# A change to a kernel

A Trainium2 kernel in raw Bass. Each change is traced through the code before it is run; then its result is given, and at the end why.

## The inputs

From the reference program:

~~~python
D_MODEL = 1024
BATCH = 1
SEQ = 256
DEPTH = 2
GRID_W = 64
CTX_LEN = 256
HEAD_DIM = 64
N_HEADS_TOTAL = D_MODEL // HEAD_DIM
A_HEADS = N_HEADS_TOTAL // 2
A_KV_HEADS = A_HEADS // 4
A_REP = A_HEADS // A_KV_HEADS
B_HEADS = N_HEADS_TOTAL // 4
C_HEADS = N_HEADS_TOTAL // 4
DIFF_DIM = HEAD_DIM // 2
WIN_H_MAX = 8
WIN_W = 16
Q_BLOCK = 128
FFN_DIM = ((8 * D_MODEL // 3 + 127) // 128) * 128
ROPE_THETA = 10000.0
EPS = 1e-6
IN_SIZES = (A_HEADS * HEAD_DIM, A_KV_HEADS * HEAD_DIM, A_KV_HEADS * HEAD_DIM,
            B_HEADS * HEAD_DIM, B_HEADS * HEAD_DIM, B_HEADS * HEAD_DIM,
            C_HEADS * HEAD_DIM, C_HEADS * HEAD_DIM, C_HEADS * HEAD_DIM)
IN_COLS = A_HEADS * HEAD_DIM + 2 * A_KV_HEADS * HEAD_DIM + 3 * B_HEADS * HEAD_DIM + 3 * C_HEADS * HEAD_DIM
N_META = 16
BLOCK = 128
N_PAD = BLOCK - N_META
FOX_HEADS = 8
FOX_HEAD_DIM = D_MODEL // 16
FOX_WIDTH = FOX_HEADS * FOX_HEAD_DIM
GLA_HEADS = 4
GLA_WIDTH = D_MODEL // 2
GLA_DK = GLA_DV // 2
def setup_inputs(seed=0):
    out = dict(first_inputs(seed))
    for name, value in second_inputs(seed + 1).items():
        if name != "x":
            out[name + "_2"] = value
    return out
def setup_inputs(seed=0):
    import zlib
    import numpy as np
    out = dict(_drawn_inputs(seed))
    spreads = {}
    factors = {'g_norm1': 8.0,
     'gq_a': 8.0,
     'gk_a': 8.0,
     'gq_b': 8.0,
     'gk_b': 8.0,
     'rpb_b': 8.0,
     'gq_c': 8.0,
     'gk_c': 8.0,
     'lambda_q1': 6.446,
     'lambda_k1': 5.477,
     'lambda_q2': 5.983,
     'lambda_k2': 3.208,
     'g_subln': 22.815,
     'g_norm2': 5.505,
     'conv_b': 5.971,
     'g_gla_out_2': 95.966,
     'g_post_ffn1_2': 24.032,
     'g_pre_ffn2_2': 22.549,
     'g_post_ffn2_2': 45.577,
     'w_alpha_up_2': 4.149,
     'b_alpha_2': 8.0,
     'b_f_2': 64.0,
     'g_pre_ffn1_2': 8.0,
     'g_pre_mix_2': 8.0,
     'g_post_mix_2': 26.657}
    for name, (base, spread) in spreads.items():
        noise = np.random.default_rng([zlib.crc32(name.encode()), seed]).standard_normal(out[name].shape)
        drawn = base * np.exp(spread * noise) if base else spread * noise
        out[name] = __import__('jax').numpy.asarray(drawn.astype(out[name].dtype))
    for name, factor in factors.items():
        out[name] = (out[name] * factor).astype(out[name].dtype)
    return out
~~~

## The kernel

This version passes the check below. Parts that the changes do not touch are left out, as marked.

~~~python
import math
from contextlib import ExitStack
import numpy as np
import concourse.bass as bass
from concourse import mybir
F32 = mybir.dt.float32
F32R = mybir.dt.float32r
I32 = mybir.dt.int32
ALU = mybir.AluOpType
ACT = mybir.ActivationFunctionType
AX = mybir.AxisListType
P = 128
D = 1024
KT = D // P
FT = 22
TX = 256
TC = 256
T1 = TX + TC
NMETA = 16
# ... lines 20 to 23 left out
CH = KT * P
ADA_RING = 8
# ... lines 26 to 30 left out
NADA = 6 * KT
ADA_FIRST = 2 * KT
EARLY = 3
RAW_AT = 8
SUM_OUT, SUM_UP = (2, 3, 5, 6), 20
# ... lines 36 to 48 left out
def vector_rows():
    at, n = {("c", 0): 0, ("c_ctx", 0): 8}, 16
    for rows in (_ROWS1, _ROWS2):
# ... lines 52 to 60 left out
def first_chunk(j):
    return KT * (j % 2) + j // 2
# ... lines 63 to 86 left out
def plan():
    spec = []
    for l in range(2):
        spec += [(f"k{l}", ("w_qk", l, 8), 5, 5), (f"q{l}", ("w_qk", l, 0), 8, 8),
                 (f"v{l}", ("w_v", l), 5, 5), (f"out{l}", ("w_out", l), 8, 8), (f"up{l}", ("w_up", l), 44, 44),
                 (f"down{l}", ("w_down", l), 24, 8)]
# ... lines 93 to 103 left out
def groups(st):
# ... lines 105 to 110 left out
def build_program(nc, io):
# ... lines 112 to 114 left out
    with ctx:
        top = [0]
        def sb(name, shape, dtype=F32, at=None):
            size = 4 * int(np.prod(shape[1:]))
            size = -(-size // 32) * 32
            if at is None:
                at = top[0]
                top[0] += size
            return nc.alloc_sbuf_tensor_at(name, [P] + list(shape[1:]), dtype, offset=base + at)
# ... lines 124 to 130 left out
        raw = sb("raw", [P, RING, CH])
        wh = sb("wh", [P, RING, CH], F32R)
        wl = sb("wl", [P, RING, CH], F32R)
        ident = sb("ident", [P, P])
        ones = sb("ones", [P, P])
        cols = sb("cols", [P, n_rows])
        eps_col = sb("eps_col", [P, 1])
        mod = sb("mod", [P, NADA, 2])
# ... lines 139 to 145 stand in the diff
        hinv = sb("hinv", [P, 4, 2])
        arena = top[0]
        actH = sb("actH", [P, FT, T1], F32R)
        actL = sb("actL", [P, FT, T1], F32R)
# ... lines 150 to 168 left out
        weights_a = sb("weights_a", [P, 2, CH])
        assert top[0] == ffn_top
        weights_b = nc.alloc_sbuf_tensor_at("weights_b", [P, 2, CH], F32, offset=base + h_at)
        products_b = nc.alloc_sbuf_tensor_at("products_b", [P, 2, 512], F32, offset=base + h_at + 8 * CH)
# ... lines 173 to 187 left out
        ada_rest = nc.alloc_sbuf_tensor_at("ada_rest", [P, 2, CH], F32, offset=base + top[0])
        ada_raw = nc.alloc_sbuf_tensor_at("ada_raw", [P, ADA_RING, CH], F32, offset=base + arena + 4 * KT * T1)
        assert arena + 4 * (KT * T1 + ADA_RING * CH) <= probs_at
        probsT = sb("probsT", [P, 2, 2, T1])
        qkH = sb("qkH", [P, 13, T1], F32R)
        pair_top = top[0]
        top[0] = probs_at
        hln = sb("hln", [P, 2, T1])
# ... lines 196 to 202 stand in the diff
        shared_top = first_top
        top[0] = shared_top
        c_wide = sb("c_wide", [P, 2, 512])
        c_sums = sb("c_sums", [P, 2, 2 * NADA])
# ... lines 207 to 255 left out
        sp = sb("sp", [P, 3, 2, T2])
# ... lines 257 to 263 left out
        ps = ctx.enter_context(nc.psum_tensor("ps", [P, 8, BANK], F32))
# ... lines 265 to 267 left out
        ada_loaded = [sem(f"ada_loaded{s}") for s in range(ADA_RING)]
        ada_rest_loaded = [sem(f"ada_rest_loaded{s}") for s in range(2)]
        weights_loaded = [sem(f"weights_loaded{slot}") for slot in range(2)]
# ... lines 271 to 275 left out
        ada_used = sem("ada_used")
        ada_row_ready = sem("ada_row_ready")
        ada_turned = sem("ada_turned")
# ... lines 279 to 284 left out
        x_loaded = [sem(f"x_loaded{half}") for half in range(2)]
# ... lines 286 to 309 left out
        hh_ready = sem("hh_ready")
        h_ready = sem("h_ready")
# ... lines 312 to 406 left out
        norms = {}
# ... lines 408 to 412 left out
        before = None
# ... lines 414 to 422 left out
        order = sorted(norms.values(), key=lambda n: n.idx)
# ... lines 424 to 437 left out
        class PairStep:
            def __init__(self, l, n, idx, qt, m, ends):
# ... lines 440 to 449 left out
                for c in range(2):
# ... lines 451 to 464 left out
                    self.k.append([h[r0:r0 + n, self.k0:self.k0 + self.nk] for h in keys])
# ... lines 466 to 510 left out
        def ada_hook(h):
            return ADA_FIRST + 2 * h, ADA_FIRST + 2 * h + 1
        def roped_by(l, i):
            return N_ROPE * l + ropes_before[i] + 1
        S = stages
        pair0 = {"up0": 0, "up1": FT, "up1_0": 2 * FT, "up2_0": 3 * FT, "up1_1": 4 * FT, "up2_1": 5 * FT}
        X_WRITES = {"out0": 0, "down0": 1, "out1": 2, "down1": 3}
        y_tiles = {"down1_0": 0, "out_0": 8, "down2_0": 16, "down1_1": 24, "out_1": 32, "down2_1": 40}
        def presplit(st, s, first):
            return isinstance(s.j, int) and st.n0 + s.j < first.n0 + 2
# ... lines 521 to 527 stand in the diff
            sp.dma_start(rows_in[:], io["rows"].rearrange("(g p) c -> p g c", p=P)).then_inc(rows_loaded, 16)
            for j in range(ADA_FIRST):
                if j >= ADA_RING:
                    sp.wait_ge(ada_used, j - ADA_RING + 1)
                if j == RAW_AT:
# ... lines 533 to 539 stand in the diff
                down = st.name.startswith("down")
                for s in steps(sp, st.n, 12 if down else RING):
                    if st.n0 == 0 and s.j < EARLY:
                        continue
                    slot = (st.n0 + s.k) % RING
                    sp.wait_ge(l_split, st.n0 + s.j + 1)
                    if down:
                        part = s.k % 3
                        size = DOWN_PARTS[part] * P
                        src = w[bass.ds(s.over(0, 3), 1), :, part * CH:part * CH + size].rearrange("o p c -> (o p) c")
                    else:
                        size = CH
                        src = w[bass.ds(s.j + first, 1)].rearrange("o p c -> (o p) c")
                    sp.dma_start(raw[:, slot, 0:size], src).then_inc(raw_loaded[slot], 16)
            out = io["out"].rearrange("(k p) t -> p k t", p=P)
            for q in range(4):
                sp.wait_ge(last_pair, q + 1)
                sp.dma_start(out[:, 2 * q:2 * q + 2], xT[:, 2 * q:2 * q + 2, X0:T1]).then_inc(out_done, 16)
            sp.wait_ge(out_done, 64)
        @block.gpsimd
        def _(pool):
            pool.dma_start(ident[:], io["ident"]).then_inc(tables_loaded, 16)
            for half in range(2):
                ks = slice(KT // 2 * half, KT // 2 * (half + 1))
                for dst, name in ((xT[:, ks, X0:T1], "xT"), (xT[:, ks, 0:TC], "ctxT")):
                    pool.dma_start(dst, io[name].rearrange("(k p) t -> p k t", p=P)[:, ks]).then_inc(x_loaded[half], 16)
            for l in range(2):
# ... lines 567 to 571 left out
                def attention_tables():
                    pool.dma_start(band[:], io["band"]).then_inc(attn_tables, 16)
                    for qt in range(2):
                        for r in range(2):
                            first = 3 - (2 * qt + r)
                            pool.dma_start(bias_b[64 * r:64 * r + 64, qt].rearrange("p h (k c) -> p h k c", c=64),
                                           io["rpb"][l, :, :, first:first + 4, :]).then_inc(attn_tables, 16)
                if l == 0:
                    pool.wait_ge(ada_used, ADA_FIRST)
                else:
                    pool.wait_ge(h_ready, 8 * (2 * l + 1))
                pool.dma_start(blocks[:], io["blocks"]).then_inc(head_tables, 16)
                pool.dma_start(rope[:], io["rope"]).then_inc(head_tables, 16)
                if l == 0:
                    for j in range(ADA_FIRST, NADA):
                        if j >= ADA_FIRST + 2:
                            pool.wait_ge(ada_used, j - 1)
                        pool.dma_start(ada_rest[:, j % 2, :], io["w_ada"][0, j]).then_inc(ada_rest_loaded[j % 2], 16)
                        if j == ADA_FIRST + 7:
                            attention_tables()
                        if j == ADA_FIRST + 13:
# ... lines 593 to 603 left out
                if l == 0:
                    pool.wait_ge(pair_pv, PAIR_STEPS[0])
                    for j in range(2):
                        pool.dma_start(weights_a[:, j, :], io["w_ada"][1, j]).then_inc(weights_loaded[j], 16)
                    for j in range(2, NADA):
# ... lines 609 to 613 left out
                        pool.dma_start(weights[:, j % 2, :], io["w_ada"][1, j]).then_inc(weights_loaded[j % 2], 16)
            pool.wait_ge(h_ready, 24)
            pool.dma_start(xT[:, :, X2:X0], io["metaT"].rearrange("(k p) t -> p k t", p=P)).then_inc(meta_loaded, 16)
            for l in range(2):
# ... lines 618 to 621 left out
                pool.wait_ge(x_tile, 8 * post_before[norms["post_ffn1", l].idx] + 8)
# ... lines 623 to 630 left out
        def _(pe):
# ... lines 632 to 635 left out
            def tile_w(slot, t):
                return wh[:, slot, t * P:(t + 1) * P], wl[:, slot, t * P:(t + 1) * P]
            def first_group(st, high, low, base, src=(hH, hL), lo=0, T=T2, ks=range(KT)):
                tiles = [((st.n0 + c) % RING, (st.g0 + c) % 4) for c in range(GROUP)]
                for c, (slot, bank) in enumerate(tiles):
                    pe.wait_ge(l_split, RING + st.n0 + c + 1)
                    pe.wait_ge(bank_free[bank], (st.g0 + c) // 4 + 1)
                for k in ks:
                    pe.wait_ge(high, base + k + 1)
                    for slot, bank in tiles:
                        w_h, w_l = tile_w(slot, k)
                        pe.matmul(ps[:, bank, lo:T], w_h, src[0][:, k, lo:T], start=k == 0, stop=False)
                        pe.matmul(ps[:, bank, lo:T], w_l, src[0][:, k, lo:T], start=False, stop=False)
                    pe.wait_ge(low, base + k + 1)
                    for slot, bank in tiles:
                        last = pe.matmul(ps[:, bank, lo:T], tile_w(slot, k)[0], src[1][:, k, lo:T], start=False, stop=k == KT - 1)
                        if k == KT - 1:
                            last.then_inc(chunk_used, 1)
            def feature_major(st, T, src=(hH, hL), peel=0, after=None, skip=0, mid=None, lo=0, latest=None):
                for s in steps(pe, st.n, RING, peel=max(peel, skip > 0)):
                    if isinstance(s.j, int) and s.j < skip:
                        continue
                    slot, bank = (st.n0 + s.k) % RING, (st.g0 + s.k) % 4
# ... lines 659 to 661 left out
                    order = [k for k in range(KT) if k not in first] + sorted(first)
                    for k in order:
                        for ready, count in first.get(k, ()):
                            pe.wait_ge(ready, count)
                        last = product(ps[:, bank, lo:T], *tile_w(slot, k), src[0][:, k, lo:T], src[1][:, k, lo:T],
                                       k == order[0], k == order[-1])
# ... lines 668 to 672 left out
            def token_major(st, tiles, hook):
                for i, (j, w) in enumerate(groups(st)):
                    slot, banks = (st.n0 + j) % RING, [(st.g0 + j + i) % 4 for i in range(w)]
# ... lines 676 to 678 left out
                    for t, t0 in enumerate(tiles):
                        out = ps[:, banks[t // 2 if w == 2 else 0], (t % (4 // w)) * w * P:(t % (4 // w) + 1) * w * P]
                        for k in range(KT):
                            b_h, b_l = wh[:, slot:slot + w, k * P:(k + 1) * P], wl[:, slot:slot + w, k * P:(k + 1) * P]
                            last = product(out, hH[:, k, t0:t0 + P], hL[:, k, t0:t0 + P], b_h, b_l, k == 0, k == KT - 1)
# ... lines 684 to 700 stand in the diff
                pe.wait_ge(c_turn_ready, 1)
                for v in range(2):
                    for j in range(4):
                        last = pe.transpose(ps[:, 4 + 2 * v, j * P:(j + 1) * P], c_turn[:, v, j, :], ident[:])
                    last.then_inc(c_turned, 1)
            def fold_sums():
                pe.wait_ge(fold_ready, 1)
                pe.wait_ge(c_summed, 2 * NADA)
                for g in range(2):
                    last = pe.matmul(ps[64 * g:64 * g + 64, 7, 0:2 * NADA], fold[:], c_sums[:, g, :], start=True, stop=True)
                last.then_inc(ada_turned, 1)
            def down(st, T, src, p0, lo=0):
                for s in steps(pe, st.n, 12):
                    slot, bank, part = (st.n0 + s.k) % RING, (st.g0 + s.k // 3) % 4, s.k % 3
# ... lines 715 to 717 left out
                    for k in range(DOWN_PARTS[part]):
# ... lines 719 to 721 left out
                        last = product(ps[:, bank, lo:T], *tile_w(slot, k), src[0][:, kk, lo:T], src[1][:, kk, lo:T],
                                       kk == 0, kk == FT - 1)
                    last.then_inc(chunk_used, 1)
            def norm(n):
                pe.wait_ge(sq_added, (KT - 2) * (n.idx + 1))
                pe.matmul(ps[:, 5, 0:n.T], ones[:], n.nrstd[:, 0, 0:n.T], start=True, stop=False)
                pe.wait_ge(sq_ready, 8 * n.idx + 8)
                pe.matmul(ps[:, 5, 0:n.T], ones[:], n.nsq[:, 1, 0:n.T], start=False, stop=True).then_inc(ss_ready, 1)
# ... lines 730 to 734 left out
            def pair_attention(l):
                def scores(st):
# ... lines 737 to 744 left out
                    if st.bias:
                        for c in range(2):
                            last = pe.matmul(ps[:, b + c, 0:TX], ident[:], st.bias[c], start=False, stop=True,
                                             skip_group_check=True)
                    last.then_inc(pair_s, 1)
                def turn(st):
# ... lines 751 to 754 left out
                    for c in range(2):
                        for k0 in range(0, st.nk, P):
                            last = pe.transpose(ps[:, 4 + c, k0:k0 + P], probs[:, st.g % 4, c, k0:k0 + P], ident[:])
                    last.then_inc(pair_pt, 1)
                def values(st):
# ... lines 760 to 767 left out
                    for kt in range(st.nk // P):
                        for c in range(2):
                            last = pe.matmul(ps[64 * c:64 * c + 64, st.bank, st.qt * P:(st.qt + 1) * P],
                                             v_tok[:, st.k0 // P + kt, st.v[c]:st.v[c] + 64],
# ... lines 772 to 801 left out
            for g in range(n_rows // P):
                last = pe.transpose(ps[:, g // 4, (g % 4) * P:(g % 4 + 1) * P], rows_in[:, g, :], ident[:])
# ... lines 804 to 808 left out
            for l in range(2):
                tq = T1 if l == 0 else TX
                n = norms["n1", l]
                if l == 1:
                    norm(n)
                else:
                    pe.wait_ge(silu_c_ready, 1)
                    for j in range(ADA_FIRST):
                        g, slot = j // 4, j % ADA_RING
# ... lines 818 to 846 stand in the diff
                    if i == 0:
                        pe.wait_ge(head_tables, 32 * (l + 1))
                    pe.wait_ge(head_sq, N_HEADT * l + i + 1)
                    if i > l:
# ... lines 851 to 872 left out
                if l == 1:
                    first_group(S["k1"], hh_ready, h_ready, 8 * split_before[n.idx], T=T1)
                rest_ada(0)
                for i in range(GROUP, N_HEADT):
                    st, s, bank, (_, _, _, _, T) = head_chunk(l, i)
                    slot = (st.n0 + s.j) % RING
                    pe.wait_ge(l_split, RING + st.n0 + s.j + 1)
                    pe.wait_ge(bank_free[bank], (st.g0 + s.j) // 4 + 1)
                    for k in range(KT):
                        last = product(ps[:, bank, 0:T], *tile_w(slot, k), hH[:, k, 0:T], hL[:, k, 0:T], k == 0, k == KT - 1)
# ... lines 883 to 885 left out
                    for t in SUMS[i][1:]:
                        head_sums(t)
                    for t in TURNS.get(i, ()):
                        rotated(t)
# ... lines 890 to 898 stand in the diff
                pe.wait_ge(swap_ready, 64 * (l + 1))
                pe.wait_ge(bias_ready, l + 1)
                next(attention, None)
                pe.wait_ge(pair_l, 6 * l + 5)
                pe.wait_ge(diff_l, 2 * (l + 1))
                feature_major(S[f"out{l}"], tq, peel=1, after=None if l else widen, latest={PAIRS[-1]: ((pair_l, 6 * (l + 1)),)})
                n = norms["n2", l]
                norm(n)
                first_group(S[f"up{l}"], hh_ready, h_ready, 8 * split_before[n.idx], T=tq)
# ... lines 908 to 911 left out
            def mix(l):
                st, n = S[f"mix_{l}"], norms["pre_mix", l]
                def dense(ci):
                    kind, di = ORDER[ci]
                    slot = (st.n0 + ci) % RING
                    pe.wait_ge(l_split, RING + st.n0 + ci + 1)
                    if kind != "dense":
                        out_tiles(kind, di, slot)
# ... lines 920 to 926 left out
                    for k in range(KT):
                        last = product(ps[:, bank, lo:T2], *tile_w(slot, k), hH[:, k, lo:T2], hL[:, k, lo:T2], k == 0, k == KT - 1)
# ... lines 929 to 931 left out
                def out_tiles(kind, j, slot):
                    high, low = (foxHL[:, 0:4], foxHL[:, 4:8]) if kind == "fox" else (glaH[:], glaL[:])
                    pe.wait_ge(*((fox_l, 4 * (l + 1)) if kind == "fox" else (gla_l, l + 1)))
                    for o in range(2):
# ... lines 936 to 940 left out
                        for k in range(4):
                            last = product(ps[:, 2 + t % 4, lo:T2], *tile_w(slot, 4 * o + k), high[:, k, lo:], low[:, k, lo:],
# ... lines 943 to 991 left out
                def pairwise(lhs, rhs):
                    for h in range(4):
                        p0, t = (h % 2) * 64, h // 2
                        for c in (1, 2):
                            c0, j = TILES2[c][0], 2 * (c - 1) + t
# ... lines 997 to 1006 left out
                def cross():
                    pe.wait_ge(xlev_ready, 8 * l + 1)
                    pe.wait_ge(lev_read, 8 * l + 1)
                    for h in range(4):
                        p0, t = (h % 2) * 64, h // 2
                        k0 = edge[p0:p0 + 64, 0, t, 0:NMETA]
# ... lines 1013 to 1017 left out
                def gla_values(h):
                    half, t, hs = h % 2, h // 2, slice(h * P, (h + 1) * P)
# ... lines 1020 to 1101 left out
        def _(act):
            links = [0]
            def link(ins):
                links[0] += 1
                ins.then_inc(act_chain, 1)
                act.wait_ge(act_chain, links[0])
            def split(st, s, ahead=AHEAD):
# ... lines 1109 to 1111 left out
                slot = (base + s.k) % RING
                act.wait_ge(raw_loaded[slot], s.over(base, RING) * 16 + 16)
                act.wait_ge(chunk_used, base + s.j + 1)
                act.activation(wh[:, slot, :], raw[:, slot, :], ACT.Copy).then_inc(h_split, 1)
# ... lines 1116 to 1121 left out
            def modulated(n):
                base = 8 * split_before[n.idx]
                for k in range(KT):
                    act.wait_ge(t_ready, base + k + 1)
                    for t0, tn, c, _, _ in segments(n):
                        ins = act.activation(hH[:, k, t0:t0 + tn], n.nh32[:, k, t0:t0 + tn], ACT.Identity,
                                             bias=mod[:, (24 if n.which else 0) + k, c:c + 1])
                    ins.then_inc(hh_ready, 1)
            def root(n):
                act.wait_ge(ss_ready, n.idx + 1)
                act.activation(n.rstd, ps[:, 5, n.lo:n.T], ACT.Ln, bias=eps_col[:]).then_inc(ln_ready, 1)
                act.wait_ge(ln_ready, n.idx + 1)
                act.activation(n.rstd, n.rstd, ACT.Exp, scale=-0.5).then_inc(root_ready, 1)
            def gained(n, k):
                act.activation(hH[:, k, n.lo:T2], xs(k, n.lo), ACT.Copy, scale=col(n.which, n.layer, k)).then_inc(hh_ready, 1)
# ... lines 1137 to 1146 left out
            def exps(st):
# ... lines 1148 to 1150 left out
                for c in range(2):
                    last = act.activation(probs[:, st.g % 4, c, 0:st.nk], ps[:, st.scores + c, 0:st.nk], ACT.Exp,
                                          bias=hmax[:, st.g % 2, c:c + 1], accum_out=hsum[:, st.g % 4, c:c + 1])
                last.then_inc(pair_exp, 1)
            def pair_attention(l):
# ... lines 1156 to 1175 left out
                for i in range(n + 7):
                    if 3 <= i < n + 3:
                        copy_even(run[i - 3])
                    if 7 <= i < n + 7 and run[i - 7].last and run[i - 7].diff:
                        st = run[i - 7]
                        act.wait_ge(diff_ms, 2 * l + st.idx + 1)
                        act.activation(crs, ps[:, st.bank, 0:tq], ACT.Ln, bias=eps_col[:]).then_inc(diff_ln, 1)
# ... lines 1183 to 1213 left out
            def values_to_sbuf(st, dst, tiles, after):
                for which, (j, w) in enumerate(groups(st)):
# ... lines 1216 to 1218 left out
                    for i in range(w):
                        bank, t0, tn = (st.g0 + j + i) % 4, i * 2, min(4 // w, tiles - i * 2)
# ... lines 1221 to 1224 left out
            def mix(l):
# ... lines 1226 to 1235 left out
                for ci in range(MIX):
# ... lines 1237 to 1275 left out
                    if 0 <= h < 4 and odd:
# ... lines 1277 to 1279 left out
                        act.activation(grs[:, lo:], ps[:, 7, lo:T2], ACT.Ln, bias=eps_col[:]).then_inc(gla_ln, 1)
                        act.wait_ge(gla_ln, 4 * l + h + 1)
                        act.activation(grs[:, lo:], grs[:, lo:], ACT.Exp, scale=-0.5).then_inc(gla_rs, 1)
                    if ci == Z_AT + 1:
# ... lines 1284 to 1295 left out
                        act.activation(z2[:, 1], z2[:, 2], ACT.Ln, bias=1.0).then_inc(z_ln, 1)
# ... lines 1297 to 1315 left out
                    if 0 <= lev < GLA_LEVELS:
                        act.wait_ge(dec_in, 8 * l + lev + 2)
                        c0 = 0 if lev < 4 else NMETA
                        act.activation(dec[:, 0, :, c0:T2], dec[:, 0, :, c0:T2], ACT.Exp).then_inc(dec_ready, 1)
# ... lines 1320 to 1341 left out
            act.activation(silu_first[:, :, 0:2], silu_c[:], ACT.Copy).then_inc(silu_c_ready, 1)
            for l in range(2):
# ... lines 1344 to 1360 left out
                def head_root(i):
# ... lines 1362 to 1365 left out
                    act.activation(hln[:, i % 2, 0:T], ps[:, sum_bank(l, i), 0:T], ACT.Ln, bias=eps_col[:]).then_inc(head_ln, 1)
                    act.wait_ge(head_ln, g + 1)
                    act.activation(hrs[:, i % 2, 0:T], hln[:, i % 2, 0:T], ACT.Exp, scale=-0.5).then_inc(head_rs, 1)
                def head_high(i):
                    t, turned, T = tiles[i][0], tiles[i][3], tiles[i][4]
# ... lines 1371 to 1425 left out
                for s in steps(act, st.n, RING, peel=1):
# ... lines 1427 to 1433 left out
                    act.activation(conv[:, r, part, 0:tq], ps[:, bank, 0:tq], ACT.Identity,
                                   bias=cols[:, bass.ds(pair + b, 1)],
                                   scale=cols[:, bass.ds(pair + tap, 1)]).then_inc(conv_mid, 1)
# ... lines 1437 to 1458 left out
            for l in range(2):
# ... lines 1460 to 1486 left out
                for s in steps(act, st.n, RING):
# ... lines 1488 to 1491 left out
                    act.activation(one(y2)(s), ps[:, bank, lo:T2], ACT.Copy,
                                   scale=gains2[:, l, 1, bass.ds(s.j, 1)]).then_inc(bank_free[bank], 1)
# ... lines 1494 to 1502 left out
        def _(dve):
            links = [0]
            def link(ins):
                links[0] += 1
                ins.then_inc(dve_chain, 1)
                dve.wait_ge(dve_chain, links[0])
            def split(st, s, ahead=AHEAD):
# ... lines 1510 to 1512 left out
                slot = (base + s.k) % RING
# ... lines 1514 to 1522 left out
            def add_square(n):
# ... lines 1524 to 1529 left out
                ins = dve.tensor_tensor(n.nrstd[:, 0, n.lo:T], n.nsq[:, 0, n.lo:T] if k == 1 else n.nrstd[:, 0, n.lo:T],
# ... lines 1531 to 1537 left out
            def transition(p, n=None, st=None):
# ... lines 1539 to 1542 left out
                def added(k):
                    dve.wait_ge(post_t, g0 + k + 1)
                    dve.tensor_tensor(xs(k, p.lo), p.nh32[:, k, p.lo:], xs(k, p.lo), ALU.add).then_inc(x_tile, 1)
# ... lines 1546 to 1563 left out
            def last_norm(p):
# ... lines 1565 to 1570 left out
                for q in range(4):
# ... lines 1572 to 1575 left out
                    dve.tensor_tensor(xT[:, t, X0:T1], p.nh32[:, t, p.lo:], xT[:, t, X0:T1], ALU.add).then_inc(last_pair, 1)
            def rest(n, k):
                dve.wait_ge(hh_ready, 8 * split_before[n.idx] + k + 1)
                dve.scalar_tensor_tensor(hL[:, k, n.lo:T2], xs(k, n.lo), col(n.which, n.layer, k), hH[:, k, n.lo:T2].bitcast(F32), ALU.mult,
                                         ALU.subtract).then_inc(h_ready, 1)
            def scaled(n, k):
                for t0, tn, c, x0, r0 in segments(n):
                    ins = dve.scalar_tensor_tensor(n.nh32[:, k, t0:t0 + tn], xT[:, k, x0:x0 + tn],
# ... lines 1584 to 1586 left out
            def shifted(n, k):
                base = 8 * split_before[n.idx]
                dve.wait_ge(t_ready, base + k + 1)
                dve.wait_ge(hh_ready, base + k + 1)
                for t0, tn, c, _, _ in segments(n):
                    ins = dve.scalar_tensor_tensor(hL[:, k, t0:t0 + tn], n.nh32[:, k, t0:t0 + tn],
                                                   mod[:, (24 if n.which else 0) + k, c:c + 1],
                                                   hH[:, k, t0:t0 + tn].bitcast(F32), ALU.add, ALU.subtract)
                ins.then_inc(h_ready, 1)
            def norm(n, before_scale=None):
                if before_scale:
                    before_scale()
                dve.wait_ge(root_ready, n.idx + 1)
                for k in range(KT + 1):
                    if k < KT:
                        scaled(n, k)
                    if k >= 1:
                        shifted(n, k - 1)
            def sum_chunk(c, loads, slot, vectors, weights, products):
                dve.wait_ge(weights_loaded[slot], 16 * loads)
# ... lines 1607 to 1670 left out
            def mix(l):
# ... lines 1672 to 1731 left out
                def edges():
# ... lines 1733 to 1737 left out
                    dve.tensor_tensor(dec[:, 1, :, 0:P], ends[1].to_broadcast([P, 2, P]), cb[:, :, 144:272],
                                      ALU.add).then_inc(dec_in, 1)
# ... lines 1740 to 1753 left out
                def evict_out(pos, kind, j):
                    for o in range(2):
# ... lines 1756 to 1770 left out
                        dve.tensor_tensor(y2[:, t, late:], y2[:, t, late:], gates[:, 8 + t, late:], ALU.add).then_inc(merge_y, 1)
# ... lines 1772 to 1865 left out
            def last_rest(t):
                if t >= 1:
                    rest(norms["pre_ffn1", 0], t - 1)
                if t >= 2:
                    add_square(norms["pre_ffn1", 0])
            dve.memset(ones[:], 1.0)
            dve.memset(eps_col[:], EPS)
            dve.memset(silu_first[:], 0.0)
# ... lines 1874 to 1884 left out
            link(last)
# ... lines 1886 to 1893 left out
                                               ("gq_c", 32 ** -0.5), ("gk_c", 1.0), ("g_subln", 1.0 - lam_init))):
                    dve.tensor_scalar(qgain[:, l, i:i + 1], col(name, l), f, None, ALU.mult)
            dve.wait_ge(lam_exp, 1)
            link(dve.tensor_tensor(lam[:, :, 4:5], lam[:, :, 3:4], lam[:, :, 2:3], ALU.subtract))
# ... lines 1898 to 1909 stand in the diff
                            last = dve.scalar_tensor_tensor(amod[:, w], mod[:, 24 * w + 8:24 * w + 16, :], 1.0,
                                                            cols[:, r:r + KT].unsqueeze(2).to_broadcast([P, KT, 2]), ALU.add,
# ... lines 1912 to 1944 stand in the diff
                    for g in range(ADA_FIRST // 4):
                        first_modulation(g)
                        scaled(n, 2 * g)
                        scaled(n, 2 * g + 1)
                        if g == 0:
                            split(Stage("", None, 0, 0, 0, 0), Step(0, AHEAD - 1, RING), 0)
# ... lines 1951 to 1960 stand in the diff
                    dve.wait_ge(head_rs, N_HEADT * l + i + 1)
                    dve.scalar_tensor_tensor(qk[:, t, 0:T], qk[:, t, 0:T], qgain[:, l, gcol:gcol + 1], hrs[:, i % 2, 0:T],
                                             ALU.mult, ALU.mult).then_inc(head_n, 1)
                def head_roped(i):
# ... lines 1965 to 1970 left out
                    link(dve.tensor_tensor(rtmp[:, b, 1], ps[:, rot_bank(l, i), 0:TX], rope[:, 2 * which + 1], ALU.mult))
                    dve.tensor_tensor(qk[:, t, 0:TX], rtmp[:, b, 0], rtmp[:, b, 1], ALU.add).then_inc(roped, 1)
# ... lines 1973 to 1976 left out
                for i in range(N_HEADT):
# ... lines 1978 to 1989 left out
                    if i == N_HEADT - 1:
                        dve.wait_ge(attn_tables, 16 * 5 * (l + 1))
                        for qt in range(2):
                            v = bias_b[:, qt]
                            last = dve.tensor_tensor(v, v, band[:].unsqueeze(1).to_broadcast([P, 4, TX]), ALU.min)
# ... lines 1995 to 2007 left out
                for first in pair_steps(l)[:2]:
                    largest(first)
                split(st, Step(0, 3, RING))
# ... lines 2011 to 2017 stand in the diff
                        tiles_of = silu_c[:].rearrange("p (s j) c -> p c j s", s=2)[:, v]
                        last = dve.tensor_copy(c_turn[:, v].rearrange("p j (s f) -> p j s f", s=2),
                                               tiles_of.unsqueeze(3).to_broadcast([P, 4, 2, 64]))
                    last.then_inc(c_turn_ready, 1)
                    dve.tensor_reduce(fold[:], ident[:].rearrange("p (s f) -> p f s", s=2), AX.X, ALU.add).then_inc(fold_ready, 1)
                tq = T1 if l == 0 else TX
                def in_out(t):
                    if t >= 2:
                        add_square(norms["n2", l])
                def in_down(t):
                    if t >= 2:
                        add_square(norms["n1", 1])
# ... lines 2030 to 2038 left out
                norm(norms["n2", l])
# ... lines 2040 to 2042 left out
                def rest_act(back, j):
                    dve.wait_ge(actH_ready, p0 + j + 1)
                    one = (slice(None), bass.ds(j, 1), slice(0, tq))
                    dve.tensor_tensor(actL[one].rearrange("p a t -> p (a t)"), act32[:, back % 2, 0:tq],
                                      actH[one].rearrange("p a t -> p (a t)").bitcast(F32), ALU.subtract).then_inc(actL_ready, 1)
                for s in steps(dve, st.n, RING, peel=1, tail=1 - l):
# ... lines 2049 to 2056 left out
                    dve.scalar_tensor_tensor(y[:, :, 1:TX], v[:, :, 0:TX - 1], cols[:, bass.ds(pair + w0, 1)],
                                             y[:, :, 1:TX], ALU.mult, ALU.add).then_inc(conv_tap, 1)
                    dve.wait_ge(conv_tap, g + 1)
                    ins = dve.scalar_tensor_tensor(y[:, :, 0:TX - 1], v[:, :, 1:TX], cols[:, bass.ds(pair + w0 + 88, 1)],
                                                   y[:, :, 0:TX - 1], ALU.mult, ALU.add)
                    ins.then_inc(bank_free[bank], 1)
                    summing = l == 0 and not (isinstance(pair, int) and pair >= SUM_UP)
                    chunk = s.over(2 * len(SUM_OUT), 2)
                    loads = s.over(2 * len(SUM_OUT), 4) + 1
                    if part == 0 and summing:
                        sum_chunk(chunk, loads, s.k // 2, (0,), weights_a, products_a)
# ... lines 2068 to 2087 left out
            dve.wait_ge(root_ready, norms["pre_ffn1", 0].idx + 1)
            for l in range(2):
                def ffn(which):
# ... lines 2091 to 2119 left out
                    for s in steps(dve, 24, 12, peel=2):
                        if s.j == 23:
                            add_square(norms[f"post_ffn{which}", l])
                        split(S[f"down{which}_{l}"], s)
                        if s.k % 3 == 2 and 8 <= s.j < 23:
                            add_square(norms[f"post_ffn{which}", l])
                ffn(1)
                transition(norms["post_ffn1", l], norms["pre_mix", l], S[f"mix_{l}"])
                mix(l)
                for s in steps(dve, 8, RING, peel=2):
                    split(S[f"out_{l}"], s)
                    if s.j >= 2:
                        add_square(norms["post_mix", l])
                transition(norms["post_mix", l], norms["pre_ffn2", l], S[f"up2_{l}"])
                ffn(2)
                if l == 0:
                    transition(norms["post_ffn2", 0], norms["pre_ffn1", 1], S["up1_1"])
            last_norm(norms["post_ffn2", 1])
def constant_tables():
    f = np.float32
    def angles(dim):
        half = dim // 2
        inv = (f(10000.0) ** (-np.arange(0, half, 2, dtype=f) / f(half))).astype(f)
        t = np.arange(TX)
        r, c = (t // 64).astype(f), (t % 64).astype(f)
        ang = np.concatenate([r[:, None] * inv, c[:, None] * inv], axis=-1).astype(f)
        cos, sin = np.cos(ang).astype(f), np.sin(ang).astype(f)
        rep = P // dim
        return [np.tile(np.repeat(v, 2, axis=1).T, (rep, 1)) for v in (cos, sin)]
    rope = np.stack(angles(64) + angles(32), axis=1)
    blocks = np.zeros((P, 3, P), f)
    i = np.arange(P)
# ... lines 2152 to 2156 left out
    c = np.arange(64)
    start = np.clip(c - 8, 0, 48)
    inside = (c[None] >= start[:, None]) & (c[None] < start[:, None] + 16)
    band = np.tile(np.where(inside, f(3e38), f(NEG)), (2, 4)).astype(f)
    causal = np.where(i[None] <= i[:, None], f(0), f(NEG)).astype(f)
    lmask = np.zeros((P, GLA_LEVELS + 1, P), np.int32)
    for lev in range(GLA_LEVELS):
        b = 1 << lev
        same = i[:, None] // (2 * b) == i[None] // (2 * b)
        lmask[:, lev] = same & (i[:, None] // b % 2 == 0) & (i[None] // b % 2 == 1)
    lmask[:, GLA_LEVELS] = np.eye(P)
    return {"ident": np.eye(P, dtype=f), "rope": rope.astype(f), "blocks": blocks, "band": band, "causal": causal, "lmask": lmask}
# ... lines 2169 to 2174 stand in the diff
    f = np.float32
    out = {"xT": a["x"][0].T, "ctxT": a["ctx"][0].T, "metaT": a["meta_tokens_2"].T, "w_alpha": a["w_alpha_up_2"]}
    rows = [a["c"].reshape(8, P), a["c_ctx"].reshape(8, P)]
    def block(v):
        return v.reshape(-1, P)
    for l in range(2):
        rows += [block(a["b_ada"][l]), block(a["g_norm1"][l]), block(a["g_norm2"][l]), block(a["conv_w"][l]),
                 block(a["conv_b"][l])]
        for name in ("gq_a", "gk_a", "gq_b", "gk_b", "gq_c", "gk_c", "g_subln"):
            v = a[name][l]
            rows.append(np.tile(v, P // v.size)[None])
        for name in ("lambda_q1", "lambda_k1", "lambda_q2", "lambda_k2"):
            rows.append(np.concatenate([a[name][l], np.zeros(P - 32, f)])[None])
    for l in range(2):
        rows += [block(a[n][l]) for n in ("g_pre_ffn1_2", "g_post_ffn1_2", "g_pre_mix_2", "g_post_mix_2",
                                          "g_pre_ffn2_2", "g_post_ffn2_2", "g_gla_out_2", "b_alpha_2")]
        rows.append(np.concatenate([a["b_f_2"][l], np.zeros(P - 8, f)])[None])
    table = np.concatenate(rows)
    n_rows = vector_rows()[1]
    out["rows"] = np.concatenate([table, np.zeros((n_rows - len(table), P), f)])
    c = np.arange(64)
    off = np.clip(c[None] - c[:, None] + 15, 0, 30)
    out["rpb"] = a["rpb_b"][:, :, 4:11, :][:, :, :, off].transpose(0, 3, 1, 2, 4)
    w = a["w_in"]
    qk = np.concatenate([w[:, :, 1536:1792], w[:, :, 0:512], w[:, :, 768:1024], w[:, :, 512:640], w[:, :, 1024:1280],
                         w[:, :, 1792:2048]], axis=2)
# ... lines 2201 to 2207 stand in the diff
    z = np.zeros((2, D, 24), f)
    small = np.concatenate([w[:, :, 1536:1544], z, w[:, :, 2568:2584], z, z, z, z[:, :, :8]], axis=2)
    gla = [w[:, :, 1544:2056], w[:, :, 2584 - 16 - 512:2584 - 16]]
    fox = [w[:, :, at + 128 * p:at + 128 * (p + 1)] for p in range(4) for at in (0, 512)]
    w2 = np.concatenate([small, gla[0], gla[1], w[:, :, 1024:1536], *fox, w[:, :, 2584:3096], w[:, :, 3096:5144]], axis=2)
    parts = {"dense": both(w2)}
    for name in ("fox", "gla"):
        v = both(a[f"w_{name}_o_2"])
        parts[name] = v.reshape(2, 4, 2, P, 512).transpose(0, 1, 3, 2, 4).reshape(2, 4, P, CH)
    out["w_mix"] = np.stack([parts[kind][:, j] for kind, j in mix_order()], axis=1)
    out["w_out2"] = both(a["w_out_2"])
    for which in (1, 2):
        out[f"w_ffn{which}_gu"] = both(a[f"w_ffn{which}_gu_2"])[:, pairs]
        out[f"w_ffn{which}_down"] = both(a[f"w_ffn{which}_down_2"])
    return out
def kernel(**inputs):
# ... lines 2224 to 2226 left out
    given = {k: np.asarray(v) for k, v in inputs.items()}
    arrays, io = {}, {}
    for name, a in {**laid_out(given), **constant_tables()}.items():
        a = np.ascontiguousarray(a)
        arrays[f"in_{name}"] = a
        io[name] = nc.dram_tensor(f"in_{name}", a.shape, mybir.dt.from_np(a.dtype), kind="ExternalInput").ap()
    io["out"] = nc.dram_tensor("out_x", (D, TX), F32, kind="ExternalOutput").ap()
    build_program(nc, io)
    r = run_bass_kernel_spmd(nc, [arrays], core_ids=[0])
    return np.ascontiguousarray(np.asarray(r.results[0]["out_x"]).T)[None]
~~~

## The check

Each version is built for the chip and then run in the instruction-level simulator with its race detector on. The run must end, and the outputs must be finite and agree with the reference within bounds. A version can fail by a data race, a semaphore race, a deadlock, NaN or inf, wrong values, a read of memory that it has not written, or a refusal by the build. The simulator fills memory that was never written with NaN and refuses most reads of bytes that still belong to an earlier tile.

## Change 1, to the kernel above

~~~diff
--- before.py
+++ after.py
@@ -139,7 +139,6 @@
         amod = sb("amod", [P, 2, KT, 2])
         qgain = sb("qgain", [P, 2, 8])
         lam = sb("lam", [P, 2, 8])
-        ada_sel = sb("ada_sel", [P, 2])
         silu_c = sb("silu_c", [P, KT, 2])
         hmax = sb("hmax", [P, 2, 2])
         hsum = sb("hsum", [P, 4, 2])
@@ -196,7 +195,7 @@
         hsq = sb("hsq", [P, 2, T1])
         hrs = sb("hrs", [P, 2, T1])
         band = sb("band", [P, TX])
-        ada_rows = sb("ada_rows", [P, 4 * P])
+        ada_turn = sb("ada_turn", [P, 2, P])
         silu_first = sb("silu_first", [P, KT, 32])
         assert top[0] <= probs_at + 16 * 2 * T1
         assert top[0] <= pair_top and pair_top <= slab_bytes, (top[0], pair_top)
@@ -521,7 +520,6 @@
         def after_tile(st, t):
             g = st.g0 + t
             return bank_free[g % 4], g // 4 + 2
-        ADA_GROUPS = NADA // 4
         block = ctx.enter_context(nc.Block())
         @block.sync
         def _(sp):
@@ -533,7 +531,7 @@
                     for c in range(EARLY):
                         sp.wait_ge(l_split, c + 1)
                         sp.dma_start(raw[:, c, :], io["w_qk"][0, KT + c]).then_inc(raw_loaded[c], 16)
-                sp.dma_start(ada_raw[:, j % ADA_RING, :], io["w_ada"][0, first_chunk(j)]).then_inc(ada_loaded[j % ADA_RING], 16)
+                sp.dma_start(ada_raw[:, j % ADA_RING, :], io["w_ada"][0, j]).then_inc(ada_loaded[j % ADA_RING], 16)
             for st in stages.values():
                 w = io[st.source[0]][st.source[1]]
                 first = st.source[2] if len(st.source) > 2 else 0
@@ -684,17 +682,14 @@
                         if t == len(tiles) - 1:
                             last.then_inc(chunk_used, w)
                         hook(i, t)
-            def ada_chunk(bank, t, chunk, pad):
-                for k in range(KT):
-                    j = 32 * (k % 4)
-                    last = pe.matmul(ps[j:j + 32, bank, t * P:(t + 1) * P], pad[:, k, :], chunk[:, k * P:(k + 1) * P],
-                                     start=k < 4, stop=k >= 4)
+            def ada_unit(bank, j, unit):
+                u = j % 4
+                for half in range(2):
+                    for r in range(4):
+                        c0 = (4 * half + r) * P
+                        last = pe.matmul(ps[32 * r:32 * r + 32, bank, 0:P], silu_first[:, 2 * u + half, :], unit[:, c0:c0 + P],
+                                         start=u == 0 and half == 0, stop=u == 3 and half == 1)
                 last.then_inc(ada_used, 1)
-            def turn_rows(bank, g, rows):
-                for t in range(4):
-                    last = pe.matmul(ps[:, bank, bass.ds(g * 8 + 2 * t, 2)], rows[:, t * P:(t + 1) * P], ada_sel[:],
-                                     start=True, stop=True)
-                last.then_inc(ada_turned, 1)
             def widen(s):
                 if s.j:
                     return
@@ -818,29 +813,21 @@
                         if j % 4 == 0 and g >= 2:
                             pe.wait_ge(ada_row_ready, g - 1)
                         pe.wait_ge(ada_loaded[slot], 16 * (j // ADA_RING + 1))
-                        ada_chunk(3 + g % 2, j % 4, ada_raw[:, slot, :], silu_first)
-                        if j % 4 == 3 and g >= 1:
-                            pe.wait_ge(ada_row_ready, g)
-                            turn_rows(7 - (g - 1) % 2, g - 1, ada_rows)
+                        ada_unit(3 + g % 2, j, ada_raw[:, slot, :])
                         if j == 2 * 4 - 1:
                             norm(n)
                         if j == 3 * 4 - 1:
                             first_group(S["k0"], hh_ready, h_ready, 0, T=T1, ks=range(0, 2))
-                    first_group(S["k0"], hh_ready, h_ready, 0, T=T1, ks=range(2, 4))
-                    pe.wait_ge(ada_row_ready, ADA_FIRST // 4)
-                    turn_rows(6, ADA_FIRST // 4 - 1, ada_rows)
-                    first_group(S["k0"], hh_ready, h_ready, 0, T=T1, ks=range(4, KT))
+                    first_group(S["k0"], hh_ready, h_ready, 0, T=T1, ks=range(2, KT))
                 def rest_ada(h):
                     if l == 1:
                         return
                     g = (ADA_FIRST + 2 * h) // 4
                     if h % 2 == 0:
                         pe.wait_ge(ada_row_ready, g)
-                        if h:
-                            turn_rows(7, g - 1, ada_rows)
                     for j in ada_hook(h):
                         pe.wait_ge(ada_rest_loaded[j % 2], 16 * (h + 1))
-                        ada_chunk(6, j % 4, ada_rest[:, j % 2, :], silu_first)
+                        ada_unit(6, j, ada_rest[:, j % 2, :])
                 tiles = head_tiles(l)
                 def head_sums(i):
                     _, _, size, _, T = tiles[i]
@@ -890,9 +877,6 @@
                 attention = pair_attention(l)
                 early = next(attention)
                 token_major(S[f"v{l}"], [t * P for t in range(4)], in_values)
-                if l == 0:
-                    pe.wait_ge(ada_row_ready, ADA_GROUPS)
-                    turn_rows(7, ADA_GROUPS - 1, ada_rows)
                 for t in range(4):
                     pe.wait_ge(*after_tile(S[f"v{l}"], t))
                 pe.wait_ge(qk_low, N_HEADT * (l + 1))
@@ -1898,12 +1882,14 @@
             for l in range(2):
                 dve.tensor_scalar(lam[:, l, 6:7], lam[:, l, 4:5], 0.6 * math.exp(-0.3 * l) - 0.8, None, ALU.add)
             for l in range(2):
-                def modulation(t0, t1, groups):
-                    dve.wait_ge(ada_turned, ADA_GROUPS + 1 if l else groups)
-                    products = ps[:, 7, 2 * t0:2 * t1].rearrange("p (t c) -> p t c", c=2)
+                def biased(t0, t1, products):
                     r = row["b_ada", l]
                     link(dve.tensor_tensor(mod[:, t0:t1], products,
                                            cols[:, r + t0:r + t1].unsqueeze(2).to_broadcast([P, t1 - t0, 2]), ALU.add))
+                def modulation(t0, t1):
+                    if l:
+                        dve.wait_ge(ada_turned, 1)
+                        biased(t0, t1, ps[:, 7, 2 * t0:2 * t1].rearrange("p (t c) -> p t c", c=2))
                     for w, name in ((0, "g_norm1"), (1, "g_norm2")):
                         if t0 <= 24 * w + 8 < t1:
                             r = row[name, l]
@@ -1912,33 +1898,34 @@
                                                             ALU.mult)
                     link(last)
                     dve.sem_inc(mod_ready, 1)
-                def ada_rows_of(g, bank):
+                def ada_turned_of(g, bank):
                     dve.wait_ge(ada_used, 4 * g + 4)
-                    if g:
-                        dve.wait_ge(ada_turned, g)
-                    dve.tensor_copy(ada_rows[:], ps[:, bank, :]).then_inc(ada_row_ready, 1)
+                    dve.transpose(ada_turn[:, g % 2], ps[:, bank, 0:P]).then_inc(ada_row_ready, 1)
+                def columns(g):
+                    return ada_turn[:, g % 2].rearrange("p (i w) -> p i w", w=32)[:, :, 0:2]
                 def rest_rows(h):
                     if l == 0 and h % 2:
-                        ada_rows_of((ADA_FIRST + 2 * h) // 4, 6)
+                        g = (ADA_FIRST + 2 * h) // 4
+                        ada_turned_of(g, 6)
+                        dve.wait_ge(ada_row_ready, g + 1)
+                        biased(4 * g, 4 * g + 4, columns(g))
                 def first_modulation(g):
-                    dve.wait_ge(ada_turned, g + 1)
+                    dve.wait_ge(ada_row_ready, g + 1)
                     pair, r, gain = slice(2 * g, 2 * g + 2), row["b_ada", 0], row["g_norm1", 0] + 2 * g
                     shift_scale = mod[:, 0:2 * KT].rearrange("p (v k) c -> p k v c", v=2)[:, pair]
                     bias = cols[:, r:r + 2 * KT].rearrange("p (v k) -> p k v", v=2)[:, pair]
                     for i in range(2):
-                        turned = ps[:, 7 - g % 2, 8 * g + 4 * i:8 * g + 4 * i + 4].rearrange("p (v c) -> p v c", c=2)
-                        last = dve.tensor_tensor(shift_scale[:, i], turned, bias[:, i].unsqueeze(2).to_broadcast([P, 2, 2]), ALU.add)
+                        last = dve.tensor_tensor(shift_scale[:, i], columns(g)[:, 2 * i:2 * i + 2], bias[:, i].unsqueeze(2).to_broadcast([P, 2, 2]), ALU.add)
                     link(last)
                     link(dve.scalar_tensor_tensor(amod[:, 0, pair], mod[:, KT + 2 * g:KT + 2 * g + 2, :], 1.0,
                                                   cols[:, gain:gain + 2].unsqueeze(2).to_broadcast([P, 2, 2]), ALU.add, ALU.mult))
                 if l == 0:
                     n = norms["n1", 0]
                     dve.wait_ge(tables_loaded, 16)
-                    link(dve.tensor_reduce(ada_sel[:], ident[:].rearrange("p (j c) -> p c j", c=32)[:, 0:2, :], AX.X, ALU.add))
-                    ada_rows_of(0, 3)
+                    ada_turned_of(0, 3)
                     for _ in range(KT - 2):
                         add_square(n)
-                    ada_rows_of(1, 4)
+                    ada_turned_of(1, 4)
                     for c in range(AHEAD - 1):
                         split(Stage("", None, 0, 0, 0, 0), Step(0, c, RING), 0)
                     dve.wait_ge(root_ready, 1)
@@ -1951,10 +1938,10 @@
                         shifted(n, 2 * g)
                         shifted(n, 2 * g + 1)
                         if g < 2:
-                            ada_rows_of(g + 2, 3 + g % 2)
+                            ada_turned_of(g + 2, 3 + g % 2)
                     dve.sem_inc(mod_ready, 1)
                 else:
-                    norm(norms["n1", 1], before_scale=lambda: modulation(0, NADA, ADA_GROUPS))
+                    norm(norms["n1", 1], before_scale=lambda: modulation(0, NADA))
                 tiles = head_tiles(l)
                 def head_scaled(i):
                     t, gcol, _, _, T = tiles[i]
@@ -2011,7 +1998,7 @@
                 rest_rows(15)
                 split(st, Step(0, 4, RING))
                 if l == 0:
-                    modulation(ADA_FIRST, NADA, ADA_GROUPS)
+                    modulation(ADA_FIRST, NADA)
                 pair_attention(l)
                 if l == 0:
                     for v in range(2):
@@ -2169,6 +2156,10 @@
 def packed(w):
     k, n = w.shape
     return w.reshape(k // P, P, n // P, P).transpose(2, 1, 0, 3).reshape(n // P, P, k)
+def grouped(w):
+    order = [first_chunk(j) for j in range(ADA_FIRST)] + list(range(ADA_FIRST, NADA))
+    v = w.reshape(4, 2, P, NADA, 4, 32)[:, :, :, order].reshape(4, 2, P, NADA // 4, 4, 4, 32)
+    return v.transpose(3, 0, 2, 1, 5, 4, 6).reshape(NADA, P, CH)
 def halved(w):
     return w.T.reshape(NADA, 2, 64, 2, 512).transpose(0, 3, 2, 1, 4).reshape(NADA, P, CH)
 def laid_out(a):
@@ -2201,7 +2192,7 @@
     v = np.concatenate([w[:, :, 640:768], w[:, :, 1280:1536], w[:, :, 2048:2304]], axis=2)
     both = lambda w: np.stack([packed(w[l]) for l in range(2)])
     out["w_qk"], out["w_v"] = both(qk), both(v)
-    out["w_ada"], out["w_out"], out["w_down"] = np.stack([packed(a["w_ada"][0]), halved(a["w_ada"][1])]), both(a["w_out"]), both(a["w_down"])
+    out["w_ada"], out["w_out"], out["w_down"] = np.stack([grouped(a["w_ada"][0]), halved(a["w_ada"][1])]), both(a["w_out"]), both(a["w_down"])
     pairs = np.arange(2 * FT).reshape(2, FT).T.ravel()
     out["w_up"] = both(a["w_up"])[:, pairs]
     w = a["w_in_2"]
~~~

### Trace

1. The hunks in order.
- `ada_sel` (32 B after padding) goes.
- `ada_rows` [P, 512] becomes `ada_turn` [P, 2, 128], so `silu_first` moves down 1024 B.
- `ADA_GROUPS` goes.
- SP loads `w_ada[0, j]` instead of `first_chunk(j)`.
- `ada_chunk` and `turn_rows` become `ada_unit`, which writes `ps[32r:32r+32, bank, 0:128]` and increments `ada_used`.
- The main loop, `rest_ada` and the tail of v0 lose their `turn_rows` calls, two of which carried waits on `ada_row_ready`.
- DVE: `biased`, `modulation`, `ada_turned_of` (a transpose from banks 3, 4 and 6) and `columns`; `ada_turned` is now awaited only at 1.
- Host: `grouped` orders layer 0 of `w_ada`.

2. Does the host layout match `ada_unit`? `reshape(4, 2, P, NADA, 4, 32)` splits row = (2u+half)·128+p and column = chunk·128+r·32+w. After `order`, the axes are u, half, p, g, t, r, w. `transpose(3, 0, 2, 1, 5, 4, 6)` gives g, u, p, half, r, t, w. Entry j = 4g+u therefore has column half·512+r·128+t·32+w. `c0 = (4 * half + r) * P` picks (half, r), and the lhsT `silu_first[:, 2 * u + half, :]` is the matching 128 rows. The output at partition 32r+c, column 32t+w, sums over all 8 row blocks when u has run 0..3. The contraction is right.

3. Are the accumulation flags right? `start` is true at u=0, half=0 for each r, and `stop` at u=3, half=1. The four starts share a bank but lie in four quadrants. The Trainium skill's PSUM page says a start clears bits for the bank only on the quadrants written, so no start harms another r. A group now stays open over four units, so a foreign start in that bank between units would matter. For j=0..15 the banks are 3, 4, 3, 4; `norm(n)` at j=7 writes bank 5, after that group's stop. `first_group` at j=11 also comes after group 2's stop. For the rest, bank 6 is open from even h to odd h. The old code filled all 512 columns of bank 6 across the same span with head work around it. `sum_bank` and `rot_bank` are left out, but T=512 sums fill a whole bank, which could not have shared bank 6 then.

4. Transpose. `dve.transpose(ada_turn[:, g % 2], ps[:, bank, 0:P])` is [128,128] fp32 from PSUM to SBUF. The skill's VectorE page describes a grid of independently transposed 32×32 blocks. Block (r, t): input [32r+c, 32t+w] becomes [32r+w, 32t+c]. Partition 32r+w is the element within chunk t, and `columns(g)` takes c = 0, 1 of each t, giving [P, 4, 2]. All 32 rows of each quadrant are written, rows 2..31 being zero from the memset of `silu_first`, so nothing unwritten is read. One PSUM input and an SBUF output are legal for VectorE; no fp32 limit is stated.

5. Does the first-group order match? For g=0, `first_chunk` of j=0..3 is 0, 8, 1, 9. `columns(0)[:, 2i:2i+2]` is thus (shift i, scale i), and `shift_scale[:, i]` is [P, v, c] with v = shift, scale. For g=3: 6, 14, 7, 15, likewise. From j=16 the order is natural, and `biased(4g, 4g+4, columns(g))` fits; h=1 gives g=4, h=3 gives 5, h=15 gives 11, covering chunks 16..47.

6. Bank reuse. In the loop, g=2 (bank 3) waits `ada_row_ready >= 1`, the transpose of group 0; g=3 (bank 4) waits 2. Then `rest_ada(0)` waits 4 and h=2 waits 5, the transpose of group 4 out of bank 6; h=14 waits 11. Each start follows the previous reader. The removed wait for 4 before ks 4..7: the remaining `first_group` waits `hh_ready` 8, which needs `scaled(n, 6..7)`, behind `first_modulation(3)` and its wait for 4. Later writers of banks 3 and 4 follow the transposes.

7. The last removed wait is `ada_row_ready` 12 after v0. Could PE write bank 6 while group 11 is transposed? The DVE call is `rest_rows(15)`, before `pair_attention(l)`. The first two score steps already ran before DVE reached it (the two `largest` calls precede it), when the old code held bank 6, so they avoid it. Later writes there, such as `values`, need turned probabilities; the token-wise division through `hinv` must precede the turn because `values` sums out the keys with features on partitions. Those lines are left out; a reciprocal belongs on VectorE by the ScalarE page, and on DVE it is issued behind `rest_rows(15)`, whose `biased` ends in a `link` wait. Nothing printed shows an unordered writer, though this is the least visible link.

8. Is `ada_turn` overwritten too soon? Slot 0 is written for g=0, then g=2 after `first_modulation(0)`, whose `link(last)` waits for its reads. Slot 1: g=1, then g=3 after `first_modulation(1)`. g=4 follows `first_modulation(2)`; thereafter each `biased` links. Reads after the transpose wait `ada_row_ready, g + 1`, as the skill requires for same-engine dependence. Closed.

9. Progress. DVE needs `ada_used` 4, then 8, before `root_ready`; PE reaches j=7 before `norm(n)`. `first_group` at j=11 needs features 0 and 1, which need only groups 0 and 1. `ada_turned_of(2)` wants 12, already issued, and `ada_turned_of(3)` wants 16; PE has issued all 16 before ks 2..7. At j=12 PE waits 2, already reached. No cycle. `ada_turned` is incremented once by `fold_sums`, and layer 1 waits 1.

10. Memory. From `probs_at`: three 4096 B tensors, `band` to 13312, `ada_turn` to 14336, `silu_first` to 15360; the limit is 16·2·512 = 16384. These bytes belong to probs slot 3, first written by the exps of step 3, which need `hmax` from a `largest` later than the first two, issued by DVE after `rest_rows(15)`. That call waits `ada_used` 48, so PE has finished with `silu_first` too. `silu_first` now uses bytes that were `ada_rows`; the placement of `rows_in` is left out.

11. `mod` and `amod`. `mod[:, 16:48]` is written earlier than before, but only DVE's `modulation` and consumers behind `mod_ready` or later norms read it. `modulation(16, 48)` takes w=1 only, since 32 lies within and 8 does not, so `last` is defined. `mod_ready` counts are unchanged. The removed `ada_sel` link has no other reader, and later links follow the `lam` and `qgain` writes.

12. No fault follows from the printed lines. The riskiest access is the group 11 transpose out of bank 6 without the old PE wait, held by DVE's order before `pair_attention(l)`; the reuse inside the groups is closed by `pe.wait_ge(ada_row_ready, g)`. The forecast is a pass, with a bank race at that point the main doubt.

Verdict before the run: it passes the check (chance of passing: 85 in 100).

### Result

The version passed the check. It also gave the right result on a Trainium2 chip.

## Why change 1 passed

A near version failed with a data race:

~~~text
PsumBankConflict: PSUM bank conflict (core 0): PE WRITE(ps) and the earlier DVE READ(ps) both use PSUM bank 6, partitions 0-31, and nothing orders them: the earlier instruction is DVE instruction #90 and engine PE is only synchronized with DVE instructions through #85.
Prior Instruction I-17119 : DVE StreamTranspose wait:S[ada_used]>=20 out=[dt.float32@ada_turn_101_set:[[256, 128], [1, 128]]] in=[dt.float32@ps_set+3072:[[4096, 128], [1, 128]]]  update:S[ada_row_ready]++1
[cut]
~~~

From that version to this one (the hunks that bear on the fault; 3 others are left out):

~~~diff
--- before.py
+++ after.py
@@ -683,10 +683,10 @@
                             last.then_inc(chunk_used, w)
                         hook(i, t)
-            def ada_unit(bank, at, j, unit):
+            def ada_unit(bank, j, unit):
                 u = j % 4
                 for half in range(2):
                     for r in range(4):
                         c0 = (4 * half + r) * P
-                        last = pe.matmul(ps[32 * r:32 * r + 32, bank, at:at + P], silu_first[:, 2 * u + half, :], unit[:, c0:c0 + P],
+                        last = pe.matmul(ps[32 * r:32 * r + 32, bank, 0:P], silu_first[:, 2 * u + half, :], unit[:, c0:c0 + P],
                                          start=u == 0 and half == 0, stop=u == 3 and half == 1)
                 last.then_inc(ada_used, 1)
@@ -825,8 +825,8 @@
                     g = (ADA_FIRST + 2 * h) // 4
                     if h % 2 == 0:
-                        pe.wait_ge(ada_row_ready, g - 1)
+                        pe.wait_ge(ada_row_ready, g)
                     for j in ada_hook(h):
                         pe.wait_ge(ada_rest_loaded[j % 2], 16 * (h + 1))
-                        ada_unit(6, g % 2 * P, j, ada_rest[:, j % 2, :])
+                        ada_unit(6, j, ada_rest[:, j % 2, :])
                 tiles = head_tiles(l)
                 def head_sums(i):
@@ -1899,7 +1899,7 @@
                     link(last)
                     dve.sem_inc(mod_ready, 1)
-                def ada_turned_of(g, bank, at):
+                def ada_turned_of(g, bank):
                     dve.wait_ge(ada_used, 4 * g + 4)
-                    dve.transpose(ada_turn[:, g % 2], ps[:, bank, at:at + P]).then_inc(ada_row_ready, 1)
+                    dve.transpose(ada_turn[:, g % 2], ps[:, bank, 0:P]).then_inc(ada_row_ready, 1)
                 def columns(g):
                     return ada_turn[:, g % 2].rearrange("p (i w) -> p i w", w=32)[:, :, 0:2]
@@ -1907,5 +1907,5 @@
                     if l == 0 and h % 2:
                         g = (ADA_FIRST + 2 * h) // 4
-                        ada_turned_of(g, 6, g % 2 * P)
+                        ada_turned_of(g, 6)
                         dve.wait_ge(ada_row_ready, g + 1)
                         biased(4 * g, 4 * g + 4, columns(g))
~~~

The place most easily broken is bank 6, the one PSUM bank used by every group from 4 to 11. PE starts group g at even h in `rest_ada`; DVE still has to transpose group g-1 out of the same bank. The line that keeps it right is `pe.wait_ge(ada_row_ready, g)`. At h=2, g is 5, and five increments mean that the transposes of groups 0 to 4 are complete.

The near version alternated two quarters of the bank with `g % 2 * P` and waited only for `g - 1`. Its message names the read: a StreamTranspose waiting `ada_used` >= 20, which is group 4 (4*4+4), at `ps_set+3072`, which is bank 6 at column 0. The write is PE into bank 6, partitions 0-31, likely r=0 of group 5 at column 128, after a wait for only 4, met by group 3's transpose.

The columns were disjoint, yet the message counts a conflict by bank. The PSUM page gives the deciding rule: two engines in one bank and 32-partition quadrant collide, disjoint columns included. The near version on a chip: not run. The kernel before this change also waited for `g` at that place. Groups 0 to 3 alternate whole banks 3 and 4, so `g - 1` is enough there.

The trace in hindsight. The forecast was right. Step 6 decided it: h=2 "waits 5, the transpose of group 4 out of bank 6", and h=14 waits 11; both counts hold. Step 1 is false in "two of which carried waits on `ada_row_ready`": three lost call sites did, the main loop's `pe.wait_ge(ada_row_ready, g)` among them. That wait, 3 at j=15, is covered by step 6's argument through `first_modulation(3)`. Step 3 on `sum_bank` and `rot_bank`, step 7 on the use of `hinv`, and step 10 on `rows_in` rested on left-out lines. The pass settles step 7's doubt about group 11 for the simulator's race detector; the chip run gave right values.

To carry over. When matmul output is repacked into a smaller part of one PSUM bank that another engine drains, check that the wait before the next group covers the last reader of the whole bank and quadrant; disjoint columns give no protection.
